# Down-projection weight-sum copies in DRAM scratch: P7 copied earlier on the SP queue, P4 and P6 issued from the ACT queue during the output projection

A Trainium2 kernel in raw Bass, reviewed for correctness before it was run.

## The reference

~~~python
import jax, jax.numpy as jnp
from jax import lax
import numpy as np
D_MODEL = 1024
BATCH = 1
SEQ = 1024
DEPTH = 1
DEC_BATCH = 8
DEC_SEQ = 4
PAST_LEN = 8192
PAGE_SIZE = 128
HEAD_DIM = 64
N_HEADS = 8
D_ATTN = N_HEADS * HEAD_DIM
D_CONV = D_MODEL - D_ATTN
CONV_WIDTH = 3
WINDOWS = (128, 512, 2048)
DILATIONS = (1, 4, 16)
MAX_WINDOW = max(WINDOWS)
Q_BLOCK = 128
D_IN = 3 * D_ATTN + 3 * D_CONV
D_FF = -(-8 * D_MODEL // (3 * 256)) * 256
RMS_EPS = 1e-6
ATTN_SCALE = HEAD_DIM ** -0.5
NEG_INF = -1e30
kernel_name = "hymba_longnet_shortconv_step"
def rms_norm(x, g):
    xf = x.astype(jnp.float32)
    y = xf * lax.rsqrt(jnp.mean(xf * xf, axis=-1, keepdims=True) + RMS_EPS)
    return (y * g.astype(jnp.float32)).astype(x.dtype)
def alibi_slopes():
    return jnp.exp2(-8.0 * jnp.arange(1, N_HEADS + 1, dtype=jnp.float32) / N_HEADS)
def _project(xn, w_in):
    b, t, _ = xn.shape
    z = xn @ w_in
    q, k, v, hc, gb, gc = jnp.split(
        z, [D_ATTN, 2 * D_ATTN, 3 * D_ATTN, 3 * D_ATTN + D_CONV, 3 * D_ATTN + 2 * D_CONV], axis=-1)
    heads = lambda a: a.reshape(b, t, N_HEADS, HEAD_DIM)
    return heads(q), heads(k), heads(v), hc, gb, gc
def _short_conv(u_ext, w_conv, t):
    acc = w_conv[0] * u_ext[:, 0:t]
    for i in range(1, CONV_WIDTH):
        acc = acc + w_conv[i] * u_ext[:, i:i + t]
    return acc
def _dilated_prompt(q, k, v, window, dilation, slopes):
    b, s, h, hd = q.shape
    nk = window // dilation
    n_sub = s // dilation
    nb = -(-n_sub // Q_BLOCK)
    lp = nb * Q_BLOCK
    def classes(a, front):
        a = a.reshape(b, n_sub, dilation, h, hd).transpose(0, 2, 1, 3, 4)
        return jnp.pad(a, ((0, 0), (0, 0), (front, lp - n_sub), (0, 0), (0, 0)))
    qb = classes(q, 0).reshape(b, dilation, nb, Q_BLOCK, h, hd)
    kidx = jnp.arange(nb)[:, None] * Q_BLOCK + jnp.arange(Q_BLOCK + nk)[None, :]
    kb = jnp.take(classes(k, nk), kidx, axis=2)
    vb = jnp.take(classes(v, nk), kidx, axis=2)
    s_qk = jnp.einsum('brnqhd,brnkhd->brnhqk', qb, kb) * ATTN_SCALE
    dist = jnp.arange(Q_BLOCK)[:, None] + nk - jnp.arange(Q_BLOCK + nk)[None, :]
    key_sub = kidx - nk
    valid = (dist >= 0)[None] & (dist <= nk)[None] & (key_sub >= 0)[:, None, :]
    bias = -slopes[:, None, None] * (dilation * dist).astype(jnp.float32)[None]
    s_qk = jnp.where(valid[None, None, :, None], s_qk + bias, NEG_INF)
    m = s_qk.max(-1)
    p = jnp.exp(s_qk - m[..., None])
    l = p.sum(-1)
    o = jnp.einsum('brnhqk,brnkhd->brnqhd', p, vb) / jnp.swapaxes(l, -1, -2)[..., None]
    def back(a):
        a = a.reshape((b, dilation, lp) + a.shape[4:])[:, :, :n_sub]
        return jnp.swapaxes(a, 1, 2).reshape((b, s) + a.shape[3:])
    return back(jnp.swapaxes(m, -1, -2)), back(jnp.swapaxes(l, -1, -2)), back(o)
def _dilated_sample(q, k_all, v_all, n_past, window, dilation, slopes):
    t = q.shape[1]
    nk = window // dilation
    j = jnp.arange(nk + 1)
    idx = n_past + jnp.arange(t)[:, None] - dilation * j[None, :]
    valid = idx >= 0
    idx = jnp.maximum(idx, 0)
    kg = k_all[:, idx]
    vg = v_all[:, idx]
    s_qk = (jnp.einsum('bthd,btjhd->bhtj', q, kg) * ATTN_SCALE
            - slopes[:, None, None] * (dilation * j).astype(jnp.float32))
    s_qk = jnp.where(valid, s_qk, NEG_INF)
    m = s_qk.max(-1)
    p = jnp.exp(s_qk - m[..., None])
    l = p.sum(-1)
    o = jnp.einsum('bhtj,btjhd->bthd', p, vg) / jnp.swapaxes(l, 1, 2)[..., None]
    return jnp.swapaxes(m, 1, 2), jnp.swapaxes(l, 1, 2), o
def _merge_branches(parts):
    m = jnp.stack([p[0] for p in parts])
    l = jnp.stack([p[1] for p in parts])
    o = jnp.stack([p[2] for p in parts])
    w = l * jnp.exp(m - m.max(0, keepdims=True))
    return (w[..., None] * o).sum(0) / w.sum(0)[..., None]
def _finish(x, attn_o, conv_o, w_out, norm_ffn_g, w_gate, w_up, w_down):
    b, t, _ = x.shape
    mix = jnp.concatenate([attn_o.reshape(b, t, D_ATTN).astype(x.dtype), conv_o], axis=-1)
    h = x + mix @ w_out
    hn = rms_norm(h, norm_ffn_g)
    return h + (jax.nn.silu(hn @ w_gate) * (hn @ w_up)) @ w_down
def _layer_prompt(x, norm_mix_g, w_in, w_conv, w_out, norm_ffn_g, w_gate, w_up, w_down):
    t = x.shape[1]
    xn = rms_norm(x, norm_mix_g)
    q, k, v, hc, gb, gc = _project(xn, w_in)
    slopes = alibi_slopes()
    qf, kf, vf = q.astype(jnp.float32), k.astype(jnp.float32), v.astype(jnp.float32)
    parts = [_dilated_prompt(qf, kf, vf, w, d, slopes) for w, d in zip(WINDOWS, DILATIONS)]
    attn_o = _merge_branches(parts)
    u = gc * hc
    u_ext = jnp.pad(u, ((0, 0), (CONV_WIDTH - 1, 0), (0, 0)))
    conv_o = gb * _short_conv(u_ext, w_conv, t)
    y = _finish(x, attn_o, conv_o, w_out, norm_ffn_g, w_gate, w_up, w_down)
    keep = min(MAX_WINDOW, t)
    return y, k[:, t - keep:], v[:, t - keep:], u_ext[:, -(CONV_WIDTH - 1):]
def _layer_sample(x, k_buf, v_buf, conv_buf, norm_mix_g, w_in, w_conv, w_out,
                  norm_ffn_g, w_gate, w_up, w_down):
    t = x.shape[1]
    xn = rms_norm(x, norm_mix_g)
    q, k, v, hc, gb, gc = _project(xn, w_in)
    slopes = alibi_slopes()
    n_past = k_buf.shape[1]
    k_all = jnp.concatenate([k_buf.astype(k.dtype), k], axis=1).astype(jnp.float32)
    v_all = jnp.concatenate([v_buf.astype(v.dtype), v], axis=1).astype(jnp.float32)
    qf = q.astype(jnp.float32)
    parts = [_dilated_sample(qf, k_all, v_all, n_past, w, d, slopes)
             for w, d in zip(WINDOWS, DILATIONS)]
    attn_o = _merge_branches(parts)
    u = gc * hc
    u_ext = jnp.concatenate([conv_buf.astype(u.dtype), u], axis=1)
    conv_o = gb * _short_conv(u_ext, w_conv, t)
    y = _finish(x, attn_o, conv_o, w_out, norm_ffn_g, w_gate, w_up, w_down)
    return y, k, v, u_ext[:, -(CONV_WIDTH - 1):]
def setup_inputs(seed: int = 0) -> dict:
    key = jax.random.key(seed)
    ks = jax.random.split(key, 16)
    f32 = jnp.float32
    n_buf = min(MAX_WINDOW, PAST_LEN)
    def nrm(k, shape, scale):
        return jax.random.normal(k, shape, f32) * scale
    return {
        'x_prompt': nrm(ks[0], (BATCH, SEQ, D_MODEL), 1.0),
        'x_sample': nrm(ks[1], (DEC_BATCH, DEC_SEQ, D_MODEL), 1.0),
        'state_attn_k': nrm(ks[2], (DEPTH, DEC_BATCH, n_buf, N_HEADS, HEAD_DIM), 1.0),
        'state_attn_v': nrm(ks[3], (DEPTH, DEC_BATCH, n_buf, N_HEADS, HEAD_DIM), 1.0),
        'state_conv': nrm(ks[4], (DEPTH, DEC_BATCH, CONV_WIDTH - 1, D_CONV), 1.0),
        'norm_mix_g': 1.0 + nrm(ks[5], (DEPTH, D_MODEL), 0.01),
        'w_in': nrm(ks[6], (DEPTH, D_MODEL, D_IN), D_MODEL ** -0.5),
        'w_conv': nrm(ks[7], (DEPTH, CONV_WIDTH, D_CONV), CONV_WIDTH ** -0.5),
        'w_out': nrm(ks[8], (DEPTH, D_ATTN + D_CONV, D_MODEL), (D_ATTN + D_CONV) ** -0.5),
        'norm_ffn_g': 1.0 + nrm(ks[9], (DEPTH, D_MODEL), 0.01),
        'w_gate': nrm(ks[10], (DEPTH, D_MODEL, D_FF), D_MODEL ** -0.5),
        'w_up': nrm(ks[11], (DEPTH, D_MODEL, D_FF), D_MODEL ** -0.5),
        'w_down': nrm(ks[12], (DEPTH, D_FF, D_MODEL), D_FF ** -0.5),
        'norm_final_g': 1.0 + nrm(ks[13], (D_MODEL,), 0.01),
    }
def reference(x_prompt, x_sample, state_attn_k, state_attn_v, state_conv, norm_mix_g, w_in,
              w_conv, w_out, norm_ffn_g, w_gate, w_up, w_down, norm_final_g):
    yp, ys = x_prompt, x_sample
    kp_l, vp_l, cp_l, ks_l, vs_l, cs_l = [], [], [], [], [], []
    for layer in range(DEPTH):
        yp, kp, vp, cp = _layer_prompt(yp, norm_mix_g[layer], w_in[layer], w_conv[layer],
                                       w_out[layer], norm_ffn_g[layer], w_gate[layer],
                                       w_up[layer], w_down[layer])
        ys, ks, vs, cs = _layer_sample(ys, state_attn_k[layer], state_attn_v[layer],
                                       state_conv[layer], norm_mix_g[layer], w_in[layer],
                                       w_conv[layer], w_out[layer], norm_ffn_g[layer],
                                       w_gate[layer], w_up[layer], w_down[layer])
        kp_l.append(kp); vp_l.append(vp); cp_l.append(cp)
        ks_l.append(ks); vs_l.append(vs); cs_l.append(cs)
    y_prompt = rms_norm(yp, norm_final_g)
    y_sample = rms_norm(ys, norm_final_g)
    new_k_prompt = jnp.stack(kp_l)
    new_v_prompt = jnp.stack(vp_l)
    new_conv_prompt = jnp.stack(cp_l)
    new_k_sample = jnp.stack(ks_l)
    new_v_sample = jnp.stack(vs_l)
    new_conv_sample = jnp.stack(cs_l)
    return (y_prompt, y_sample, new_k_prompt, new_v_prompt, new_conv_prompt,
            new_k_sample, new_v_sample, new_conv_sample)
_drawn_inputs = setup_inputs
def setup_inputs(seed=0):
    import zlib
    import numpy as np
    out = dict(_drawn_inputs(seed))
    spreads = {}
    factors = {'norm_mix_g': 3.827,
     'norm_ffn_g': 39.864,
     'norm_final_g': 30.028,
     'state_attn_k': 2.942,
     'state_attn_v': 3.572}
    for name, (base, spread) in spreads.items():
        noise = np.random.default_rng([zlib.crc32(name.encode()), seed]).standard_normal(out[name].shape)
        drawn = base * np.exp(spread * noise) if base else spread * noise
        out[name] = __import__('jax').numpy.asarray(drawn.astype(out[name].dtype))
    for name, factor in factors.items():
        out[name] = (out[name] * factor).astype(out[name].dtype)
    return out
~~~

## The kernel before

This version passed the check below.

Parts that the change does not touch are left out, as marked.

~~~python
from contextlib import ExitStack
import numpy as np
import concourse.bass as bass
from concourse import mybir
F32 = mybir.dt.float32
F32R = mybir.dt.float32r
I32 = mybir.dt.int32
I16 = mybir.dt.int16
ALU = mybir.AluOpType
ACT = mybir.ActivationFunctionType
AX = mybir.AxisListType
P = 128
D = 1024
KT = D // P
PROMPT = 1024
NB, NT = 8, 4
SAMP = NB * NT
TOK = PROMPT + SAMP
NC = 3
CH = TOK // NC
HEADS, HD = 8, 64
DA = HEADS * HD
PAST = 2048
FF = 2816
EPS = 1e-6
LN2, LN3 = float(np.log(2.0)), float(np.log(3.0))
MASKED = -1e30
FT = FF // P
HK = FT // 2
HT = TOK // 2
QC = TOK // 4
SLOPE = [2.0 ** -(h + 1) for h in range(HEADS)]
FAR = 1536
KEYS = 4 * FAR // 16 + PAST - FAR
KBLK = KEYS // P
ROW = KEYS + SAMP
HALF = ROW // 2
QK_UNITS, V_UNITS, CONV_UNITS, OUT_UNITS = 8, 4, 12, 8
# ... lines 39 to 41 left out
RING = 3
STAGE = 2
SLOTS = 2 * RING
RAWS = 4
PAIR_FIRST, PAIR_END = 6, 20
PAIRS = list(range(PAIR_FIRST, PAIR_END, 2))
QK_JOBS = QK_UNITS * NC
VT = PROMPT // P + 1
V_JOBS = 2 * VT
CONV_JOBS = CONV_UNITS * NC
IN_JOBS = QK_JOBS + V_JOBS + CONV_JOBS
def f32(ap):
    return ap.bitcast(F32)
def build(nc, xT, w, gains, taps, conv_state, state_k, state_v, yT, kT, v_out, conv_tail):
    with ExitStack() as ctx:
        def sb(name, shape, dt=F32):
            return ctx.enter_context(nc.sbuf_tensor(name, shape, dt))
        def sem(name):
            return ctx.enter_context(nc.semaphore(name))
        with nc.sbuf_tensor("qk_place", [P, KT * TOK], F32R) as qk_place:
# ... lines 62 to 69 left out
        with nc.sbuf_tensor("late", [P, 2, KT, TOK], F32) as late:
            pass
        with nc.sbuf_tensor("combo", [P, 2, 4, 4 * HT], F32R) as combo:
# ... lines 73 to 75 left out
        with nc.sbuf_tensor("early", [P, 2, 4, TOK], F32) as early:
            pass
        with nc.sbuf_tensor("combo_b", [P, 2, 2, 4 * HT], F32R) as combo_b:
# ... lines 79 to 84 left out
        with ExitStack() as ffn:
            def over(name, shape, dt=F32):
                return ffn.enter_context(nc.sbuf_tensor(name, shape, dt))
            with nc.sbuf_tensor("third", [P, 8 * HT], F32) as third:
                pass
            combo_c = over("combo_c", [P, 2, 4 * HT], F32R)
            with nc.sbuf_tensor("norms", [P, 3, 4, HT], F32) as norms:
# ... lines 92 to 96 left out
        with nc.sbuf_tensor("v_buf", [P, 2, 2048], F32) as v_buf:
# ... lines 98 to 128 left out
        MOVING = {"P1": A11, "P2": A12, "P3": S4, "P4": A22, "P5": S1, "P6": S2, "P7": S3}
# ... lines 130 to 227 left out
        ps = ctx.enter_context(nc.psum_tensor("ps", [P, 8, 512], F32))
        qk_d = nc.dram_tensor("qk_d", [QK_UNITS, 2, P, PROMPT], F32).ap()
        h_d = nc.dram_tensor("h_d", [2, P, FT, HT], F32).ap()
        t_d = nc.dram_tensor("t_d", [HK, P, 2048], F32).ap()
        res_d = nc.dram_tensor("res_d", [P, KT, TOK], F32).ap()
# ... lines 233 to 240 left out
        h_out = [[sem(f"h_out{h}{i}") for i in range(2)] for h in range(2)]
        sums_copied, sums_added, scratch_out = sem("sums_copied"), sem("sums_added"), sem("scratch_out")
        part_in_a = {n: [sem(f"{n}_in{i}") for i in range(3)] for n in ("a11", "a12", "a21", "a22")}
        down_in = [sem(f"down_in{i}") for i in range(DOWN_RAWS)]
# ... lines 245 to 368 left out
        def piece_ready(eng, name, k):
            eng.wait_ge(part_in_a[name][k // 4], 16)
        def down_blocks(x, y):
            return w[DOWN0 + HK * x:DOWN0 + HK * x + HK].rearrange("k p n -> p k n")[:, :, 512 * y:512 * y + 512]
        def sums_blocks(product):
            return t_d.rearrange("k p n -> p k n")[:, :, 512 * W_SUMS[product]:512 * W_SUMS[product] + 512]
        def out_half(product, m):
# ... lines 376 to 389 left out
        def _(sp):
# ... lines 391 to 420 left out
                    for x in range(2):
                        sp.dma_start(v_room[4][x], state_v[i, :, 4 * b + 2 * x:4 * b + 2 * x + 2, :]).then_inc(v_ld[2], 16)
            def store_parts(j):
                n, c = QK_ORDER[j]
                tk = slice(CH * c, min(CH * c + CH, PROMPT))
                m = tk.stop - tk.start
                sp.wait_ge(row_lo_made, j + 1)
                for x, part in enumerate((row_hi, row_lo)):
                    sp.dma_start(qk_d[n, x, :, tk], f32(part[j % OUT_RING][:, 0:m])).then_inc(rows_stored[j % OUT_RING], 16)
            for u in range(QK_UNITS):
                for j in range(NC * u, NC * u + NC):
                    n, c = QK_ORDER[j]
                    if n >= 4:
                        sp.wait_ge(row_copied, j + 1)
                        sp.dma_start(kT[n - 4][:, cols(c)],
                                     out32[:, j % OUT_RING, :]).then_inc(rows_stored[j % OUT_RING], 16)
                    if j:
                        store_parts(j - 1)
                for n in {5: (9, 10), 6: (11, 12), 7: (13,)}.get(u, (u + 4,)):
                    unit(n)
                if u in FIRST_KEYS_BEHIND:
                    sp.wait_ge(raw_lo, KT)
                    sp.wait_ge(sq_done, KT)
                    load_keys(FIRST_KEYS_BEHIND.index(u))
            store_parts(QK_JOBS - 1)
            for i in range(V_JOBS):
                j, (tt, vb) = QK_JOBS + i, divmod(i, 2)
                m = P if tt < VT - 1 else SAMP
                sp.wait_ge(val_copied, i + 1)
                sp.dma_start(v_out[tt * P:tt * P + m, 256 * vb:256 * vb + 256],
                             out32[0:m, j % OUT_RING, 0:256]).then_inc(rows_stored[j % OUT_RING], 16)
                if i == 1:
                    unit(CONV0 + 2)
                if vb and tt in SCORES_BEHIND:
                    for m in SCORES_BEHIND[tt]:
                        load_keys(m + 2)
            unit(15)
            sp.wait_ge(job_done, QK_JOBS + V_JOBS)
            load_values(0)
            load_values(1)
            for n in range(9):
                unit(16 + n)
                if n == 0:
                    sp.wait_ge(val_copied, V_JOBS)
                    sp.wait_ge(rows_stored[0], 16 * rows_stored_by(QK_JOBS - 4))
                    sp.wait_ge(rows_stored[1], 16 * rows_stored_by(QK_JOBS - 3))
                    sp.wait_ge(rows_stored[2], 16 * rows_stored_by(QK_JOBS - 2))
                    sp.wait_ge(rows_stored[3], 16 * rows_stored_by(QK_JOBS - 1))
                    load_values(2)
                    load_values(3)
                if n == 1:
                    load_keys(6)
                    load_keys(7)
                if n == 2:
                    load_values(4)
                    load_values(5)
                if n == 3:
                    load_values(6)
                if n == 4:
                    load_values(7)
                    load_values(8)
                    load_values(9)
                if n == 6:
                    load_values(10)
                    load_values(11)
                    load_values(12)
                if n == 7:
                    load_values(13)
            unit(25)
            def load_part(place_, unit_, second, arrived):
                at = 512 if second else 0
                sp.dma_start(f32(place_), qk_d[unit_, :, :, at:at + 512].rearrange("x p t -> p x t")).then_inc(arrived, 16)
            def load_queries(g):
                if g:
                    sp.wait_ge(scored, KT * (g - 1) + 4)
                load_part(st_q[0], g, False, q_first_in)
            def load_keys_first(g):
                if g >= 2:
                    sp.wait_ge(scored, KT * (g - 1))
                load_part(st_k[g % 2], 4 + g, False, k_first_in[g % 2])
            def load_second(g):
                if g:
                    sp.wait_ge(scored, KT * g if g > 1 else 5)
                load_part(st_q[1] if g else q_begin, g, True, second_in)
                load_part(k_second if g else k_begin, 4 + g, True, second_in)
            def load_pair_values(g):
                if g >= 2:
                    sp.wait_ge(pv_done, 4 * (g - 1))
                sp.dma_start(st_v[g % 2], v_out[0:PROMPT, P * g:P * g + P].rearrange("(k p) n -> p k n", p=P)
                             ).then_inc(v_in[g % 2], 16)
            for s in range(OUT_RING):
                sp.wait_ge(rows_stored[s], 16 * ROWS_STORED[s])
            sp.wait_ge(s_scored, 8)
            sp.wait_ge(s_biased, 2)
            load_queries(0)
            load_keys_first(0)
            sp.wait_ge(job_done, jobs_through(OUT0 - RING))
            load_second(0)
            load_pair_values(0)
            sp.dma_start(sums_blocks("P5"), down_blocks(0, 0)).then_inc(sums_copied, 16)
            sp.wait_ge(job_done, IN_JOBS)
            load_keys_first(1)
            load_queries(1)
            load_pair_values(1)
            load_second(1)
            load_keys_first(2)
            unit(26)
            load_pair_values(2)
            load_queries(2)
            load_second(2)
            load_keys_first(3)
            unit(27)
            load_pair_values(3)
            load_queries(3)
            load_second(3)
            unit(28)
            sp.wait_ge(turned, fills_through(STEPS - 1))
            sp.wait_ge(tail_done, 4)
            sp.dma_start(conv_tail, tail_sb[:, :, :]).then_inc(y_out, 16)
            for k in range(KT):
                sp.dma_start(res[:, k, :], xT[:, k, :]).then_inc(x_in[k], 16)
            sp.wait_ge(sums_added, 16 * 4)
            for product in ("P6", "P4"):
                sp.dma_start(sums_blocks(product), sums_blocks("P5")).then_inc(sums_copied, 16)
            sp.dma_start(sums_blocks("P7"), down_blocks(0, 1)).then_inc(sums_copied, 16)
            for u in range(OUT0 + 3 + STAGE, FFN0):
                unit(u)
            sp.wait_ge(y_out, 16)
            def load_raw(what, f):
                at, no = RAW_AT[what, f], RAW_NO[what, f]
                if no == 1 and at < STAGE:
                    sp.wait_ge(w_split, 2 * (FFN0 - STAGE + at) + 2)
                elif no > 1:
                    was, g = RAW_LOADS[at][no - 2]
                    for key in raw_used(was, g):
                        split_ready(sp, key)
                    if was == "gate" and g in PAIRS:
                        sp.wait_ge(pair_sum, pair_sums(g, "second", 3))
                sp.dma_start(raws[at], w[FFN0 + LOAD[what, f]]).then_inc(raw_in[at], 16)
            def store_hidden(h, f):
                sp.wait_ge((hidden1, hidden2)[h], f + 1)
                if f >= 2:
                    sp.wait_ge(h_out[h][f % 2], 16 * (f // 2))
                sp.dma_start(h_d[h, :, f, :].rearrange("p (x t) -> p x t", x=2), b2_of(f) if h else b1[f % 2]
                             ).then_inc(h_out[h][f % 2], 16)
            def put_away(k):
                sp.dma_start(res_d[:, k, :], res[:, k, :]).then_inc(scratch_out, 16)
            def load_hidden(name, piece):
                i, j = int(name[1]) - 1, int(name[2]) - 1
                k, n = 4 * piece, 3 if piece == 2 else 4
                f = HK * j + k
                sp.dma_start(place(HOME[name][k], n).rearrange("p (k t) -> p k t", k=n),
                             h_d[i, :, f:f + n, :]).then_inc(part_in_a[name][piece], 16)
            def load_down(n):
                s = STEP_ORDER[n]
                i, k = divmod(s, HK)
                if n >= DOWN_RAWS:
                    low_ready(sp, STEP_ORDER[n - DOWN_RAWS], 0)
                product = DOWN_PRODUCTS[i]
                if product in W_PLAIN:
                    x, y = W_PLAIN[product]
                    source = w[DOWN0 + HK * x + k][:, 512 * y:512 * y + 512]
                else:
                    source = t_d[k][:, 512 * W_SUMS[product]:512 * W_SUMS[product] + 512]
                sp.dma_start(down_words(s), source).then_inc(down_in[n % DOWN_RAWS], 16)
            for f in range(2):
                load_raw("gate", f)
                load_raw("up", f)
            load_raw("gate", 2)
            store_hidden(0, 0)
            put_away(0)
            put_away(1)
            store_hidden(1, 0)
            put_away(2)
            put_away(3)
            load_raw("up", 2)
            put_away(4)
            put_away(5)
            load_raw("gate", 3)
            store_hidden(1, 1)
            put_away(6)
            put_away(7)
            load_raw("up", 3)
            store_hidden(0, 1)
            load_raw("gate", 4)
            store_hidden(0, 2)
            store_hidden(1, 2)
            load_raw("up", 4)
            load_raw("gate", 5)
            store_hidden(0, 3)
            store_hidden(1, 3)
            load_raw("up", 5)
            sp.wait_ge(scratch_out, 16 * KT)
            load_raw("gate", 6)
            load_raw("up", 6)
            store_hidden(0, 4)
            store_hidden(1, 4)
            load_raw("up", 7)
            load_raw("gate", 7)
            for a in PAIRS:
                n = a + 2
                store_hidden(0, a - 1)
                store_hidden(1, a - 1)
                load_raw("gate", n)
                load_raw("up", n)
                if n < PAIR_END:
                    load_raw("gate", n + 1)
                load_raw("up", n + 1)
                store_hidden(0, a)
                store_hidden(1, a)
            store_hidden(0, PAIR_END - 1)
            store_hidden(1, PAIR_END - 1)
            load_raw("gate", FT - 1)
            sp.wait_ge(sub_done, SUBS * len(PAIRS))
            for k in range(KT - 2):
                sp.dma_start(res[:, k, :], res_d[:, k, :]).then_inc(x_in[k], 16)
            store_hidden(0, FT - 2)
            store_hidden(1, FT - 2)
            sp.wait_ge(sums_added, 16 * 20)
            split_ready(sp, (FT - 2, "P3"))
            split_ready(sp, (FT - 2, "P7"))
            load_down(0)
            load_down(1)
            sp.wait_ge(gate_done, GATE_NO[FT - 1, "P1"])
            load_hidden("a11", 0)
            split_ready(sp, (FT - 1, "P5"))
            load_down(2)
            split_ready(sp, (FT - 1, "P6"))
            sp.wait_ge(t_made, T_BASE[FT - 1] + 4)
            load_down(3)
# ... lines 651 to 690 left out
        def _(pool):
# ... lines 692 to 744 left out
            def add_block(product, x, y, part):
                ks = slice(3 * part, min(3 * part + 3, HK))
                pool.dma_start(sums_blocks(product)[:, ks, :], down_blocks(x, y)[:, ks, :], accum_op=ALU.add
                               ).then_inc(sums_added, 16)
            for u in range(3, OUT0):
                straight(u)
# ... lines 751 to 768 left out
            for g in range(STEPS // KT):
# ... lines 770 to 783 left out
                if g == 0:
                    pool.wait_ge(sums_copied, 16)
                add_block("P5", 0, 1, g)
                spread_reciprocals(b + 5)
# ... lines 788 to 845 left out
            straight(OUT0 + 5)
            pool.wait_ge(sums_copied, 64)
            add_block("P4", 1, 1, 0)
            straight(OUT0 + 6)
# ... lines 850 to 880 left out
            for a in PAIRS:
                part = (a - PAIR_FIRST) // 2
                for x, product in PAIR_ORDER[6:]:
                    weight_low(a + x, product)
                    if (x, product) == (0, "P5"):
                        if part == 0:
                            pool.wait_ge(sums_added, 16 * 8)
                        if 0 <= part < 4:
                            add_block("P7", 1, 1, part)
# ... lines 890 to 1454 left out
        def _(act):
# ... lines 1456 to 1489 left out
                if j == QK_JOBS + V_JOBS - 2:
                    act.wait_ge(job_done, QK_JOBS + V_JOBS)
                    copy(v_low, ps[SAMP:2 * SAMP, OWN_BANK, :]).then_inc(own_copied, 1)
                    act.wait_ge(v_summed, 1)
                act.wait_ge(job_done, j + 1)
                act.wait_ge(rows_stored[j % OUT_RING], 16 * rows_stored_by(j - OUT_RING))
                if j - OUT_RING < QK_JOBS:
                    act.wait_ge(kept, kept_through(j - OUT_RING))
                i = j - QK_JOBS
                tt, vb = divmod(i, 2)
                m = P if tt < VT - 1 else SAMP
                r = r_col[0:m, tt:tt + 1]
                src = ps[0:m, IN_BANK + tt % 6, 256 * vb:256 * vb + 256]
                if tt == VT - 1:
                    src = v_low[:, 256 * vb:256 * vb + 256]
                    act.activation(v_s[:, 256 * vb:256 * vb + 256], src, ACT.Copy, scale=r).then_inc(own_copied, 1)
                act.activation(out32[0:m, j % OUT_RING, 0:256], src, ACT.Copy, scale=r).then_inc(val_copied, 1)
            def sample_exp(b):
                act.wait_ge(s_biased, b + 1)
                act.activation(s_row, s_row, ACT.Exp, scale=-1.0, bias=s_neg[:, b:b + 1],
                               accum_out=s_sum[:, b:b + 1]).then_inc(s_exped, 1)
            def sample_turned(b):
                act.wait_ge(s_turned, b + 1)
                if b:
                    act.wait_ge(s_pv, KBLK)
                copy(s_turn[:, 0:4, :], ps[:, 0, :].rearrange("p (i r) -> p i r", i=4)).then_inc(s_copied, 1)
                copy(s_turn[:, 4:7, :], ps[:, 1, 0:384].rearrange("p (i r) -> p i r", i=3)).then_inc(s_copied, 1)
                copy(s_turn[0:SAMP, 7, :], ps[0:SAMP, 1, 384:512]).then_inc(s_copied, 1)
            def conv_high(p):
                if p == 1:
                    for j in range(QK_JOBS - OUT_RING, QK_JOBS):
                        act.wait_ge(rows_stored[j % OUT_RING], 16 * rows_stored_by(j))
                act.wait_ge(b_used, NC * p + NC)
                copy(pair_hi[:, p, :], acc_c).then_inc(conv_hi, 1)
            sample_exp(0)
            sample_turned(0)
            conv_high(0)
            sample_exp(1)
            sample_turned(1)
            conv_high(1)
            conv_high(2)
            def exponential(t, h):
                x = 2 * (t % 4) + h
                act.wait_ge(biased, 2 * t + h + 1)
                act.activation(prow(t, h), prow(t, h), ACT.Exp, scale=-1.0, bias=row_neg[:, x:x + 1],
                               accum_out=row_sum[:, x:x + 1]).then_inc(exped, 1)
            def turned_copies(t):
                for f in STEP_FILLS[t]:
                    if copies(f)[0] == 0:
                        act.wait_ge(turned, f + 1)
                        if t >= 4:
                            act.wait_ge(pv_done, t // 2 - 1)
                        if t % KT == 1:
                            copy(*first_tile(f))
                        copy(*fill_tiles(f)).then_inc(act_copied, 1)
            def sums_copy(u):
                act.wait_ge(turned, SUMS_FILL[u] + 1)
                if u >= 2:
                    act.wait_ge(mix_lo, u - 1)
                copy(*fill_tiles(SUMS_FILL[u])).then_inc(act_copied, 1)
            def exponentials(t):
                exponential(t, 0)
                exponential(t, 1)
            for g in range(STEPS // KT):
                b = KT * g
                if g:
                    sums_copy(4 * g - 2)
                    turned_copies(b - 2)
                    turned_copies(b - 1)
                exponentials(b)
                exponentials(b + 1)
                if g:
                    exponentials(b + 2)
                    exponentials(b + 3)
                    turned_copies(b)
                    turned_copies(b + 1)
                    sums_copy(4 * g - 1)
                else:
                    turned_copies(b)
                    turned_copies(b + 1)
                    exponentials(b + 2)
                    exponentials(b + 3)
                    conv_high(3)
                sums_copy(4 * g)
                turned_copies(b + 2)
                turned_copies(b + 3)
                exponentials(b + 4)
                exponentials(b + 5)
                sums_copy(4 * g + 1)
                turned_copies(b + 4)
                turned_copies(b + 5)
                exponentials(b + 6)
                exponentials(b + 7)
            turned_copies(STEPS - 2)
            turned_copies(STEPS - 1)
            sums_copy(STEPS // 2 - 1)
            def square(j):
                n, c = OUT_ORDER[j]
                act.wait_ge(h_done, j + 1)
                if j >= 1:
                    act.wait_ge(h_ss, j)
                else:
                    act.wait_ge(act_copied, COPIED[0])
                    act.wait_ge(dve_copied, COPIED[1])
                act.activation(ps[:, 5, 0:QC], res[:, n, quarter(c)], ACT.Square).then_inc(h_sq, 1)
            def bank_of(f):
                return 6 if f % 2 else 2
            def keep_p1(f):
                act.wait_ge(gate_done, GATE_NO[f, "P1"])
                if f >= 2:
                    act.wait_ge(h_out[0][f % 2], 16 * (f // 2))
                copy(b1[f % 2], two_banks(bank_of(f))).then_inc(p1_kept, 1)
            def keep_u2(f):
                act.wait_ge(gate_done, GATE_NO[f, "P6"])
                if f not in PAIRED:
                    act.wait_ge(h_out[1][(f - 1) % 2], 16 * ((f - 1) // 2 + 1))
                elif f > PAIR_FIRST:
                    act.wait_ge(h_out[1][f % 2], 16 * (f // 2))
                copy(b2_of(f), two_banks(bank_of(f))).then_inc(u2_kept, 1)
            def keep_p7(f):
                act.wait_ge(gate_done, GATE_NO[f, "P7"])
                if f > 1:
                    act.wait_ge(hidden2, f - 1 if f in PAIRED else f)
                if f in PAIRED:
                    act.wait_ge(u3_made, f - PAIR_FIRST + 1)
                copy(b3_of(f), two_banks(0)).then_inc(p7_kept, 1)
            def silu_first(f):
                if f:
                    first_gate_ready(act, f)
                    act.activation(b1[f % 2], b1[f % 2], ACT.Silu).then_inc(silu1, 1)
                else:
                    act.wait_ge(gate_done, GATE_NO[0, "G1"])
                    act.wait_ge(half_spread, 2)
                    act.activation(b1[0], two_banks(6), ACT.Silu).then_inc(silu1, 1)
            def silu_second(f):
                if f:
                    second_gate_ready(act, f)
                    act.activation(b2_of(f), b2_of(f), ACT.Silu).then_inc(silu2, 1)
                else:
                    act.wait_ge(gate_done, GATE_NO[0, "G2"])
                    act.activation(b2, two_banks(0), ACT.Silu).then_inc(silu2, 1)
            def weight_high(f, product):
                free_slots(act, POS[f, product], 1 if f else 2)
                if product in ("G", "P1", "P2"):
                    raw_ready(act, "gate", f)
                elif product in ("U", "P3"):
                    raw_ready(act, "up", f)
                elif product == "A1":
                    raw_ready(act, "gate", f)
                elif product == "A4":
                    raw_ready(act, "gate", f + 1)
                elif product[0] in "AB":
                    group = "first" if product[0] == "A" else "second"
                    if product[1] in "23":
                        act.wait_ge(pair_sum, pair_sums(f, group, 2 if product[1] == "2" else 3))
                    else:
                        act.wait_ge(pair_sum, pair_sums(f + (product == "B4"), "fourth", 0))
                elif f in PAIRED and product == "P7":
                    act.wait_ge(t_made, THIRD_BASE + f - PAIR_FIRST + 1)
                elif f in PAIRED:
                    act.wait_ge(pair_sum, pair_sums(f, "t", ("P5", "P6").index(product)))
                else:
                    act.wait_ge(t_made, T_BASE[f] + ("P5", "P6", "P7", "P4").index(product) + 1)
                copy(w_hi_row[:, half_slots(f, product)], half_unit(f, product)).then_inc(half_hi, 1)
            def down_highs(s):
                i, k = divmod(s, HK)
                product, n = DOWN_PRODUCTS[i], AT[s]
                act.wait_ge(down_in[n % DOWN_RAWS], 16 * (n // DOWN_RAWS + 1))
                if s in EXTRA_NO:
                    if product == "P4":
                        act.wait_ge(tile_done, TILES[5])
                    else:
                        low_ready(act, 4 * HK - 1, 1)
                elif RING_NO[s] < SLOTS:
                    free_slots(act, DOWN_POS + RING_NO[s], 1)
                else:
                    step_through(act, RING_STEPS[RING_NO[s] - SLOTS])
                copy(down_weights(s)[0], down_words(s)).then_inc(down_high, 1)
                if product in ("P1", "P2", "P4"):
                    piece_ready(act, DOWN_FROM[product], k)
                else:
                    act.wait_ge(act_sums, BLOCK_SUMS + SUMS_NO[product, k])
                copy(down_moving(s)[0], down_source(s)).then_inc(down_high, 1)
            def half_sqrt(h):
                act.wait_ge(norm_mean, h + 1)
                act.activation(r_half[:, h, :], r_half[:, h, :], ACT.Sqrt).then_inc(norm_root, 1)
            def half_wide(h):
                act.wait_ge(norm_rec, h + 1)
                if h:
                    act.wait_ge(half_spread, h)
                for i in range(3):
                    act.activation(wide_h[:, i, :], ones[:, :], ACT.Copy, scale=r_half[:, h, i:i + 1]).then_inc(half_broad, 1)
            for j in range(COLUMNS_BEHIND + 1):
                square(j)
            half_sqrt(0)
            half_wide(0)
            for j in range(COLUMNS_BEHIND + 1, ROWS_BEHIND + 1):
                square(j)
            for k in range(4):
                combo_high(A11, y11, k, Y11_AT[k])
            square(ROWS_BEHIND + 1)
            for k in range(4):
                combo_high(A12, y12, k, Y12_AT[k])
            weight_high(0, "G")
            for j in range(ROWS_BEHIND + 2, OUT_JOBS - 2):
                square(j)
            square(OUT_JOBS - 2)
            weight_high(0, "U")
            square(OUT_JOBS - 1)
            half_sqrt(1)
            half_wide(1)
# ... lines 1701 to 2703 left out
QK_ORDER = [(n, c) for n in range(QK_UNITS) for c in range(NC)]
OUT_ORDER = [(n, c) for c in range(4) for n in (0, 1)] + [(2, c) for c in range(4)] + [
    (n, c) for h in range(2) for n in range(3, OUT_UNITS) for c in (2 * h, 2 * h + 1)]
OUT_JOBS = len(OUT_ORDER)
HALF_END = [max(j for j, (n, c) in enumerate(OUT_ORDER) if c // 2 == h) + 1 for h in range(2)]
COLUMNS_BEHIND, ROWS_BEHIND = HALF_END[0] + 1, HALF_END[0] + 3
RSTD_BANK = [6, 0]
HALF_TILES = [0, P, QC - P]
CONV_RING = 5
OUT_RING = 4
IN_BANK = 2
OWN_BANK = IN_BANK + (VT - 1) % 6
STEPS = 4 * KT
FIRST_KEYS_BEHIND = [1, 2]
SCORES_BEHIND = {1: (0, 1), 5: (2, 3)}
LATE_SCORES_BEHIND = {3: (4, 5), 11: (6, 7)}
VALUES_BEHIND = {3: (0, 1, 2), 11: (3, 4, 5, 6), 18: (7, 8, 9), 22: (10, 11, 12), 25: (13,)}
VALUE_ROOM = [0, 1, 2, 3, 0, 1, 2, 0, 1, 4, 0, 1, 4, 0]
VALUES_LOADED = [16, 16, 32, 32, 32, 32, 48, 48, 48, 80, 64, 64, 112, 80]
VALUES_GONE = [0, 0, 0, 0, 1, 2, 3, 5, 6, 7, 8, 9, 10, 11]
PRODUCTS = ["P1", "P2", "P6", "P7", "P5", "P4", "P3"]
FIRST_GATES = [(0, "G1"), (0, "U1"), (1, "P1"), (1, "P2"), (0, "G2"), (0, "U2"), (1, "P7"), (2, "P1"), (1, "P4"), (1, "P6"),
               (2, "P2"), (1, "P5"), (2, "P7"), (2, "P6"), (1, "P3"), (2, "P5"), (2, "P4"), (2, "P3")]
FIRST_POS = {(0, "G"): 0, (0, "U"): 2, (1, "P1"): 4, (1, "P2"): 5, (1, "P7"): 10, (2, "P1"): 11, (1, "P4"): 6, (1, "P6"): 7,
             (2, "P2"): 8, (1, "P5"): 9, (2, "P7"): 12, (2, "P6"): 13, (1, "P3"): 14, (2, "P5"): 15, (2, "P4"): 16, (2, "P3"): 17}
SUB_SLOTS = {"1": ("p1", "p2"), "2": ("p6", "p7"), "3": ("p5", "p4"), "4": ("p3",)}
SUB_ORDER = [p for name in "1234" for p in SUB_SLOTS[name]]
SUBS = 2 * len(SUB_ORDER)
BLOCK_LOWS = {"p7": 1, "p5": 2, "p6": 3, "p3": 4}
PAIR_ORDER = [(0, "P1"), (1, "P1"), (0, "A1"), (0, "P6"), (0, "A2"), (1, "P6"), (0, "A3"), (0, "P7"), (0, "A4"), (0, "P5"),
              (0, "B1"), (1, "P7"), (0, "B2"), (1, "P5"), (0, "B3"), (0, "P3"), (0, "B4"), (1, "P3")]
PRODUCTS_AHEAD = ["P1", "P2", "P6", "P7", "P5", "P4"]
PAIRED = range(PAIR_FIRST, PAIR_END)
ORDER = FIRST_GATES + [(f, n) for f in range(3, PAIR_FIRST) for n in PRODUCTS] + [(a + x, n) for a in PAIRS for x, n in PAIR_ORDER] + [
    (f, n) for f in range(PAIR_END, FT) for n in PRODUCTS]
LOADS = [(what, f) for f in range(FT) for what in ("gate", "up")]
LOAD = {what: i for i, what in enumerate(LOADS)}
DOWN0 = FFN0 + len(LOADS)
RAW_AT = {(what, f): (2 * f + x) % 3 for f in range(PAIR_FIRST) for x, what in enumerate(("gate", "up"))}
# ... lines 2743 to 2745 left out
RAW_LOADS = [[what for what in RAW_AT if RAW_AT[what] == at] for at in range(RAWS)]
RAW_NO = {what: i + 1 for loads in RAW_LOADS for i, what in enumerate(loads)}
GATED = {f: i + 1 for i, f in enumerate((1, 2, 3, 4, 5, 20, 21))}
THIRD_BASE = 4 * (PAIR_FIRST - 1)
T_BASE = {f: 4 * (i - 1) + (len(PAIRED) if f >= PAIR_END else 0) for f, i in GATED.items()}
BLOCK_SUMS, FIRST_PARTS = 16, 32
POS, GATE_NO, HI_NO, LO_NO, GATE_AT, SUB_AT = {}, {}, {}, {}, {}, {}
DVE_LOWS = [(2, "P2"), (1, "P5"), (2, "P7"), (2, "P6")]
# ... lines 2754 to 2784 left out
DOWN_POS = lay_out()
DOWN_PRODUCTS = ["P1", "P6", "P5", "P3", "P2", "P7", "P4"]
CHAIN_STARTS = ["P1", "P2", "P7"]
DOWN_STEPS = len(DOWN_PRODUCTS) * HK
LAST_STEP = DOWN_STEPS - HK
DOWN_RAWS = 8
POOL_STEPS = 6
FIRST_SUMS = 3
DOWN_FROM = {"P1": "a11", "P6": "a11", "P5": "s1", "P3": "s1", "P2": "a12", "P7": "a21", "P4": "a22"}
W_PLAIN = {"P1": (0, 0), "P3": (1, 1), "P2": (1, 0)}
W_SUMS = {"P5": 0, "P7": 1, "P4": 2, "P6": 3}
MINUS = ["P5", "P3", "P7"]
HOME = {"a11": [("a", i) for i in range(8, 19)],
# ... lines 2798 to 2801 left out
EXTRA = [(("a", 8), ("a", 10)), (("a", 12), ("a", 14)), (("a", 16), ("a", 0)), (("a", 2), ("b", 11)), (("b", 13), ("a", 18))]
SUMS_NO = {(n, k): 3 * k + x for k in range(HK) for n, x in (("P5", 1), ("P7", 2), ("P6", 3))}
SUMS_NO.update({("P3", k): 3 * HK + k + 1 for k in range(HK)})
SPLIT = ["P2", "P4"]
TILES = [4 * (i + len([n for n in DOWN_PRODUCTS[:i] if n in SPLIT])) for i in range(len(DOWN_PRODUCTS))]
EXTRA_NO = {HK * i + SLOTS + e: e for i in (4, 6) for e in range(len(EXTRA))}
RING_STEPS = [x for x in range(DOWN_STEPS) if x not in EXTRA_NO]
RING_NO = {x: r for r, x in enumerate(RING_STEPS)}
# ... lines 2810 to 2817 left out
STEP_ORDER = step_order()
AT = {x: n for n, x in enumerate(STEP_ORDER)}
PUTS_BEHIND = {25: 1, 36: 2, 47: 3, 69: 5}
LATE_BEHIND = {48: [(0, 0)], 54: [(0, 1)], 49: [(0, 2), (0, 3)], 75: [(1, 0)], 70: [(1, 1)], 76: [(1, 2)], 71: [(1, 3)]}
PARTS_BEHIND = {61: [0, 1], 62: [2, 3]}
PART_PUT = [TILES[4], TILES[4] + 4, TILES[6], TILES[6] + 4]
COLUMN_BANK, ROW_BANK = [0, 0, 2], [2, 4, 6, 2]
# ... lines 2825 to 2832 left out
MADE = [(n, k) for n in ("y11", "y12", "y21", "y22", "s3") for k in range(4)] + [
# ... lines 2834 to 2836 left out
FIRST_LOWS = {"P7": 16, "P6": 20, "P5": 24, "P3": 28}
OUT_BANKS = 4
# ... lines 2839 to 2854 left out
ROWS_STORED = [rows_stored_by(j) for j in sorted(range(QK_JOBS + V_JOBS - OUT_RING, QK_JOBS + V_JOBS), key=lambda j: j % OUT_RING)]
# ... lines 2856 to 2887 left out
FILLS, STEP_FILLS, SUMS_FILL = fills()
# ... lines 2889 to 2900 left out
COPIED = [sum(1 for f in range(len(FILLS)) if copied_by(f) == by) for by in range(2)]
# ... lines 2902 to 2927 left out
def kernel(x_prompt, x_sample, state_attn_k, state_attn_v, state_conv, norm_mix_g, w_in, w_conv, w_out,
# ... lines 2929 to 2946 left out
    args = [nc.dram_tensor(f"in_{n}", v.shape, F32, kind="ExternalInput").ap() for n, v in arrays.items()]
    args += [nc.dram_tensor(f"out_{n}", s, F32, kind="ExternalOutput").ap() for n, s in outs.items()]
# ... lines 2949 to 2960 left out
~~~

## The change

The kernel prepares sums of down-projection weight blocks in the DRAM scratch `t_d`, using plain DMA copies followed by accumulating DMAs from GpSimd. This change takes those large copies out of the SP queue's stretch just before the FFN weight loads. P7 depends on no earlier sum, so its copy moves into the attention phase. The P4 and P6 copies, which need the finished P5 sum, are issued by ScalarE after the fourth output-projection square.

~~~diff
--- before.py
+++ after.py
@@ -522,8 +522,9 @@
             load_keys_first(1)
             load_queries(1)
             load_pair_values(1)
             load_second(1)
+            sp.dma_start(sums_blocks("P7"), down_blocks(0, 1)).then_inc(sums_copied, 16)
             load_keys_first(2)
             unit(26)
             load_pair_values(2)
             load_queries(2)
@@ -538,12 +539,8 @@
             sp.wait_ge(tail_done, 4)
             sp.dma_start(conv_tail, tail_sb[:, :, :]).then_inc(y_out, 16)
             for k in range(KT):
                 sp.dma_start(res[:, k, :], xT[:, k, :]).then_inc(x_in[k], 16)
-            sp.wait_ge(sums_added, 16 * 4)
-            for product in ("P6", "P4"):
-                sp.dma_start(sums_blocks(product), sums_blocks("P5")).then_inc(sums_copied, 16)
-            sp.dma_start(sums_blocks("P7"), down_blocks(0, 1)).then_inc(sums_copied, 16)
             for u in range(OUT0 + 3 + STAGE, FFN0):
                 unit(u)
             sp.wait_ge(y_out, 16)
             def load_raw(what, f):
@@ -1591,8 +1588,12 @@
                 else:
                     act.wait_ge(act_copied, COPIED[0])
                     act.wait_ge(dve_copied, COPIED[1])
                 act.activation(ps[:, 5, 0:QC], res[:, n, quarter(c)], ACT.Square).then_inc(h_sq, 1)
+                if j == 3:
+                    act.wait_ge(sums_added, 16 * 4)
+                    for product in ("P4", "P6"):
+                        act.dma_start(sums_blocks(product), sums_blocks("P5")).then_inc(sums_copied, 16)
             def bank_of(f):
                 return 6 if f % 2 else 2
             def keep_p1(f):
                 act.wait_ge(gate_done, GATE_NO[f, "P1"])
~~~

## The check

The check is the build for the chip, then a run in the instruction-level simulator with its race detector on. The run must end, and the outputs must be finite and agree with the reference within bounds. The ways it can end:

A. it passes
B. a data race: two accesses to the same memory (SBUF, PSUM or DRAM) that nothing orders, a PSUM bank conflict among them
C. a semaphore race: a wait that different increments can meet, or an increment or clear that is not ordered with a wait and can change what the wait sees
D. deadlock or hang: instructions wait on each other for ever, whether the build finds the cycle, the simulator stops, or the run times out
E. NaN or inf turns up in an output or on the way
F. wrong values: finite, but they differ from the reference by more than the check allows
G. a read of memory that was never written or still holds another tile's data, or an access out of bounds
H. the build refuses the kernel: no space, an operand or instruction that the hardware rules do not allow, or a check of the builder such as low-precision accumulation
I. the chip stops the program with an error

## The review, before the run

**Semaphore `sums_copied`, the main risk.**
- Before the change, SP issued the P5 copy (+16) and then no other copy until `sp.wait_ge(sums_added, 16 * 4)`. Those four increments come from `add_block("P5", 0, 1, g)`, which GpSimd issues only after `pool.wait_ge(sums_copied, 16)`. The wait for 16 therefore had one possible source. The next three copies were collected together by `pool.wait_ge(sums_copied, 64)`.
- After the change, SP issues P5 (+16) before `sp.wait_ge(job_done, IN_JOBS)` and P7 (+16) right after `load_second(1)`. Both can be in flight while GpSimd waits for 16.
- SP never waits on `sums_copied`, so no wait of its own on that semaphore orders P7's issue after P5's landing. Sharing a queue does not help. The Trainium skill's DMA page says completion is not FIFO per issuing engine, and that two in-flight DMAs on one semaphore can fill each other's count.

**Could something order GpSimd's wait before the P7 issue?**
- The waits on SP between the two copies are `job_done` at IN_JOBS, `scored >= 4` in `load_queries(1)`, and `scored >= 5` in `load_second(1)`.
- `scored >= 5` means steps 0 to 4 are scored. GpSimd's wait stands directly before `add_block("P5", ...)` and `spread_reciprocals(b + 5)`, with b = 0.
- By its name, the next GpSimd work after the wait serves step 5, which is scored later than step 4. Scoring step 4 cannot plausibly depend on it. `sums_added` also gives SP no edge there, because no SP wait on it stands before that place.
- A position behind `scored >= 16`, in `load_second(2)`, might be ordered through later reciprocals. This position is not.

**Consequence.** The threshold 16 can be met by P7's increment, or by a mixture of both. The accumulate into P5 could then start before P5's plain copy has landed, and the copy would overwrite addends. In simulated time P5 was issued much earlier and probably lands first, so the values may be right. The missing order remains.

The surrounding code avoids exactly this pattern. `store_hidden` waits for its previous store on the same parity semaphore. `k_first_in` and `v_in` are split by parity. `load_second(1)` waits for `scored` 5 although group 0 used the separate `q_begin` and `k_begin`.

**Wait for 64.** Four copies give 4 × 16 = 64: P5 and P7 from SP, P4 and P6 from ACT. All must land, so mixing queues is harmless at this wait.

**`sums_added`.** ACT waits for 64, which is four P5 adds. The next adds start with P4, behind `pool.wait_ge(sums_copied, 64)`. That wait needs the ACT copies issued after ACT's own wait, so no later increment can meet the 64. The later 16 * 8 and 16 * 20 waits keep their totals.

**DRAM hazards on `t_d`.**
- P4 and P6 read the P5 columns after all P5 adds. They write disjoint 512-column ranges, and two reads of P5 are safe.
- P7's columns have no earlier user shown. Its adds follow the wait for 64.
- `load_down` reads come after `sp.wait_ge(sums_added, 16 * 20)`.

**Deadlock.** Square 3 handles `OUT_ORDER[3] = (1, 1)`, which needs only output units 0 and 1. GpSimd reaches its wait for 64 after `straight(OUT0 + 5)`. ACT's wait for 64 P5 increments depends on adds already issued in the attention loop. No cycle appears. `j == 3` is reached once, in the first `square` loop, so exactly two ACT copies are issued.

**Build rules.** A plain same-dtype DRAM-to-DRAM copy is allowed from ACT. Slices and shapes match the earlier SP copies.

**Numerics and reads of unwritten memory.** The arithmetic is the same. P6 and P4 are still copies of the finished P5.

**Least trusted place.** `sp.dma_start(sums_blocks("P7"), down_blocks(0, 1)).then_inc(sums_copied, 16)` after `load_second(1)`, against `pool.wait_ge(sums_copied, 16)`. A pass would need an edge hidden in the omitted GpSimd or PE code, or a checker that orders completions on one queue.

Chances: A 13%, B 6%, C 76%, D 2%, E 0.5%, F 1%, G 0.5%, H 0.5%, I 0.5%.

Forecast: C

## The result

The version failed with a semaphore race.

~~~text
SemaphoreRace: Pool (I-1016) waits for semaphore $133 sums_copied >= 16, which can be met by SP (I-308) (incremented it to 16) and also by SP (I-317) (incremented it to 32): on hardware the wait may pass after either.
~~~

## The repair

A later version passed the same check. Against the failing version:

~~~diff
--- before.py
+++ after.py
@@ -517,30 +517,30 @@
             sp.wait_ge(job_done, jobs_through(OUT0 - RING))
             load_second(0)
             load_pair_values(0)
             sp.dma_start(sums_blocks("P5"), down_blocks(0, 0)).then_inc(sums_copied, 16)
             sp.wait_ge(job_done, IN_JOBS)
             load_keys_first(1)
             load_queries(1)
             load_pair_values(1)
             load_second(1)
-            sp.dma_start(sums_blocks("P7"), down_blocks(0, 1)).then_inc(sums_copied, 16)
             load_keys_first(2)
             unit(26)
             load_pair_values(2)
             load_queries(2)
             load_second(2)
             load_keys_first(3)
             unit(27)
             load_pair_values(3)
             load_queries(3)
             load_second(3)
             unit(28)
+            sp.dma_start(sums_blocks("P7"), down_blocks(0, 1)).then_inc(sums_copied, 16)
             sp.wait_ge(turned, fills_through(STEPS - 1))
             sp.wait_ge(tail_done, 4)
             sp.dma_start(conv_tail, tail_sb[:, :, :]).then_inc(y_out, 16)
             for k in range(KT):
                 sp.dma_start(res[:, k, :], xT[:, k, :]).then_inc(x_in[k], 16)
             for u in range(OUT0 + 3 + STAGE, FFN0):
                 unit(u)
             sp.wait_ge(y_out, 16)
             def load_raw(what, f):
~~~

## Which parts matter

Each of these was run through the same check:

- only the part of the repair at lines 526 to 526 (from `sp.dma_start(sums_blocks("P7"), down_blocks(0, 1)).then_inc(sums_copie`) of the failing version: deadlocked ("DeadlockException: Deadlock detected! / simulate(): machine quiescent with 5 timeline(s) still parked — deadlock: /   core 0 I-1199: parked on SemWait { wait: SyncWait { sync_type: semaphore, id: 133, ant_name: Some("sums_copied"), wait_mode: sem_ge_imm, wait_value: Some(64), wait_reg: None }, receive_overhead_ns: 8 }")
- only the part of the repair at lines 538 to 538 (from `sp.wait_ge(turned, fills_through(STEPS - 1))`) of the failing version: failed with a semaphore race, as before

## Why

**The lines that cause it.** Two SP copies now count on one semaphore while one GpSimd wait for the first of them is still open:
- `sp.dma_start(sums_blocks("P5"), down_blocks(0, 0)).then_inc(sums_copied, 16)`, already there;
- `sp.dma_start(sums_blocks("P7"), down_blocks(0, 1)).then_inc(sums_copied, 16)`, moved to just after `load_second(1)`;
- `pool.wait_ge(sums_copied, 16)`, under `if g == 0:`, before the first `add_block("P5", 0, 1, g)`.

**The arithmetic.** P5 raises the count from 0 to 16, and P7 raises it to 32. A wait for 16 is meant to say that P5 has landed, but nothing keeps P7's increment from arriving while that wait is pending.

The instruction numbers fit, if each wait and each DMA takes one number. After I-308 (P5) SP issues:
- the `job_done` wait, 309, and the load of `load_keys_first(1)`, 310;
- the `scored` 4 wait and the load of `load_queries(1)`, 311 and 312;
- the load of `load_pair_values(1)`, 313;
- the `scored` 5 wait and the two loads of `load_second(1)`, 314 to 316.

P7 is then I-317, the second instruction in the message.

**Why nothing orders them.** SP has no wait on `sums_copied` between the two copies. The strongest `scored` wait there is for 5. GpSimd's wait stands ahead of `spread_reciprocals(b + 5)`, and the message shows that no omitted line supplies an edge either.

Before the change P7 came after `sp.wait_ge(sums_added, 16 * 4)`. Those increments come from adds that GpSimd issues behind its wait for 16, so the wait was already over when P7 was issued.

**What the repair does.** It moves the P7 copy behind `load_second(3)` and `unit(28)`. By then SP has passed `scored` 24 in `load_second(3)` and `pv_done` 8 in `load_pair_values(3)`. The check accepts the result, so P7's issue now follows GpSimd's wait, and only P5 can meet 16. That is a real order and not a silenced message. Which hidden line carries the edge from GpSimd back to SP is not shown.

**What the partial runs show.**
- Removing the early copy alone deadlocks. In code order, SP's P5 copy comes first, then the two ACT copies after square 3. The parked instruction waits for `sums_copied` 64, which among the printed lines is `pool.wait_ge(sums_copied, 64)`. Without P7 the increments add up to 3 × 16 = 48. This is a missing increment rather than a cycle: no later instruction holds the fourth 16.
- Adding the late copy alone leaves the early one in place, and the same race is reported.

Both halves are needed, as one move.

**What has nothing to do with it.** The P4 and P6 copies on ACT, and ACT's `act.wait_ge(sums_added, 16 * 4)`, stay as they were in the version that passed. The deleted SP wait on `sums_added` was the old ordering edge, but the repair does not bring it back.

**Not settled.** The earliest safe place for P7 is unknown; positions such as behind `load_second(2)` were not run. A separate semaphore for P7, with the wait for 64 split accordingly, would attack the cause directly; not run.

## On a chip

It could do harm on a chip: by the Trainium skill's page "DMA: Bandwidth & Descriptors", each DMA engine that takes part in a copy posts its own +1, so engines that have finished both P5 and P7 can fill the count to 16 while another still owes part of P5. The accumulating DMA could then start on bytes that the plain copy has yet to write, which spoils P5 and the P4 and P6 copies made from it. How likely that is was not measured: P5 is issued well before P7, so in most runs it may have landed.

## The review in hindsight

The review was right in letter and in place. The deciding step was to ask what stands on SP between the two copies, and to list `job_done`, `scored >= 4` and `scored >= 5`. It then set these against GpSimd's wait, after which the next work, by its name, serves step 5: "Scoring step 4 cannot plausibly depend on it." The tool named exactly that wait and those two increments.

It also separated this wait from the wait for 64, where all four copies must land and mixing is harmless. It cleared the ACT copies of P4 and P6, which the repair kept.

Its remark that a place behind `scored >= 16` "might be ordered" stays open: the repair went further down, and that position was not run.

## What to carry to other kernels

When a DMA that increments a shared semaphore is moved earlier, find every wait on that semaphore that is meant to be met without that DMA, and show an edge to the moved issue from each such wait or from the landing of the copies that it counts. Being later on the same queue is not such an edge, because a DMA's count arrives engine by engine and in-flight DMAs can fill each other's counts. If a copy is taken out instead of moved, add up the increments against the highest wait: here 48 against 64 became a deadlock.
